# Compression branch: shorter main-pool slots, with separate edge tiles for the last 66-column stationary window

A Trainium2 kernel in Tile, reviewed for correctness before it was run.

## The reference

~~~python
import jax, jax.numpy as jnp
from jax import lax
import numpy as np
D_MODEL = 2048
BATCH = 1
SEQ = 512
DEPTH = 1
D_MIX = D_MODEL
D_CONV = D_MIX // 2
CONV_WIDTH = 3
N_HEADS = 8
HEAD_DIM = 128
D_ATTN = N_HEADS * HEAD_DIM
N_KV_HEADS = 2
GQA_GROUP = N_HEADS // N_KV_HEADS
D_KV = N_KV_HEADS * HEAD_DIM
N_BRANCH = 3
CMP_LEN = 32
CMP_STRIDE = 16
CMP_HIDDEN = 256
SLC_LEN = 64
N_SLC = 16
WINDOW = 512
Q_BLOCK = 128
ROPE_THETA = 10000.0
D_FF = 4 * D_MODEL
EPS = 1e-6
FORCE_BONUS = 1e4
D_IN = 3 * D_CONV + D_ATTN + 2 * N_BRANCH * D_KV + N_BRANCH * N_HEADS
kernel_name = "hybrid_shortconv_nsa_adaln_block"
def rms_norm(x, g):
    xf = x.astype(jnp.float32)
    y = xf * lax.rsqrt(jnp.mean(xf * xf, axis=-1, keepdims=True) + EPS)
    return (y * g.astype(jnp.float32)).astype(x.dtype)
def modulate(h, shift, scale):
    return h * (1 + scale[:, None, :]) + shift[:, None, :]
def rope_tables(seq):
    inv = ROPE_THETA ** (-jnp.arange(0, HEAD_DIM, 2, dtype=jnp.float32) / HEAD_DIM)
    ang = jnp.arange(seq, dtype=jnp.float32)[:, None] * inv[None, :]
    return jnp.cos(ang), jnp.sin(ang)
def apply_rope(x, cos, sin):
    xf = x.astype(jnp.float32)
    x1, x2 = jnp.split(xf, 2, axis=-1)
    c = cos[:, None, :]
    s = sin[:, None, :]
    return jnp.concatenate([x1 * c - x2 * s, x2 * c + x1 * s], axis=-1).astype(x.dtype)
def masked_softmax(s, mask):
    s = jnp.where(mask, s, jnp.finfo(jnp.float32).min)
    p = jax.nn.softmax(s, axis=-1)
    return jnp.where(mask, p, 0.0)
def split_points():
    sizes = [D_CONV, D_CONV, D_CONV, D_ATTN] + [D_KV] * (2 * N_BRANCH) + [N_BRANCH * N_HEADS]
    return [int(v) for v in np.cumsum(sizes)[:-1]]
def short_conv_mixer(u_b, u_c, u_h, conv_w, conv_b):
    v = u_c * u_h
    S = v.shape[1]
    vp = jnp.pad(v, ((0, 0), (CONV_WIDTH - 1, 0), (0, 0)))
    z = conv_b + sum(conv_w[k] * vp[:, k:k + S] for k in range(CONV_WIDTH))
    return u_b * z
def compress(kv, pe, w1, w2):
    S = kv.shape[2]
    n_cmp = (S - CMP_LEN) // CMP_STRIDE + 1
    idx = jnp.arange(n_cmp)[:, None] * CMP_STRIDE + jnp.arange(CMP_LEN)[None, :]
    blocks = kv[:, :, idx, :] + pe
    flat = blocks.reshape(blocks.shape[:3] + (CMP_LEN * HEAD_DIM,))
    return jax.nn.gelu(flat @ w1) @ w2
def nsa_attention(q, k_cmp, v_cmp, k_slc, v_slc, k_win, v_win, gates):
    B, _, S, _ = q.shape
    n_cmp = k_cmp.shape[2]
    n_slc = S // SLC_LEN
    top = min(N_SLC, n_slc)
    n_qb = S // Q_BLOCK
    scale = HEAD_DIM ** -0.5
    cmp_end = jnp.arange(n_cmp) * CMP_STRIDE + CMP_LEN - 1
    ci = jnp.arange(n_cmp)[:, None]
    sj = jnp.arange(n_slc)[None, :]
    cmp_to_slc = ((ci * CMP_STRIDE <= sj * SLC_LEN + SLC_LEN - 1)
                  & (ci * CMP_STRIDE + CMP_LEN - 1 >= sj * SLC_LEN)).astype(jnp.float32)
    k_blocks = k_slc.reshape(B, N_KV_HEADS, n_slc, SLC_LEN, HEAD_DIM)
    v_blocks = v_slc.reshape(B, N_KV_HEADS, n_slc, SLC_LEN, HEAD_DIM)
    pad = ((0, 0), (0, 0), (WINDOW, 0), (0, 0))
    k_wp = jnp.pad(k_win, pad)
    v_wp = jnp.pad(v_win, pad)
    bi = jnp.arange(B)[:, None, None, None]
    gi = jnp.arange(N_KV_HEADS)[None, :, None, None]
    blk_ids = jnp.arange(n_slc)[None, :]
    in_blk = jnp.arange(SLC_LEN)
    def one_block(qb):
        qs = qb * Q_BLOCK
        t = qs + jnp.arange(Q_BLOCK)
        qbk = lax.dynamic_slice_in_dim(q, qs, Q_BLOCK, axis=2).reshape(
            B, N_KV_HEADS, GQA_GROUP, Q_BLOCK, HEAD_DIM)
        s = jnp.einsum('bgrqd,bgnd->bgrqn', qbk, k_cmp).astype(jnp.float32) * scale
        p_cmp = masked_softmax(s, cmp_end[None, :] <= t[:, None])
        o_cmp = jnp.einsum('bgrqn,bgnd->bgrqd', p_cmp.astype(v_cmp.dtype), v_cmp)
        imp = jnp.einsum('bgrqn,nj->bgqj', p_cmp, cmp_to_slc)
        cur = (t // SLC_LEN)[:, None]
        valid = blk_ids * SLC_LEN <= t[:, None]
        forced = (blk_ids == 0) | (blk_ids == cur) | (blk_ids == cur - 1)
        score = jnp.where(valid, imp + jnp.where(forced, FORCE_BONUS, 0.0), -1.0)
        _, sel = lax.top_k(score, top)
        k_sel = k_blocks[bi, gi, sel].reshape(B, N_KV_HEADS, Q_BLOCK, top * SLC_LEN, HEAD_DIM)
        v_sel = v_blocks[bi, gi, sel].reshape(B, N_KV_HEADS, Q_BLOCK, top * SLC_LEN, HEAD_DIM)
        pos = (sel[..., None] * SLC_LEN + in_blk).reshape(B, N_KV_HEADS, Q_BLOCK, top * SLC_LEN)
        s = jnp.einsum('bgrqd,bgqkd->bgrqk', qbk, k_sel).astype(jnp.float32) * scale
        p = masked_softmax(s, (pos <= t[:, None])[:, :, None])
        o_slc = jnp.einsum('bgrqk,bgqkd->bgrqd', p.astype(v_sel.dtype), v_sel)
        kw = lax.dynamic_slice_in_dim(k_wp, qs, WINDOW + Q_BLOCK, axis=2)
        vw = lax.dynamic_slice_in_dim(v_wp, qs, WINDOW + Q_BLOCK, axis=2)
        kpos = (qs - WINDOW + jnp.arange(WINDOW + Q_BLOCK))[None, :]
        wmask = (kpos >= 0) & (kpos <= t[:, None]) & (kpos > t[:, None] - WINDOW)
        s = jnp.einsum('bgrqd,bgkd->bgrqk', qbk, kw).astype(jnp.float32) * scale
        p = masked_softmax(s, wmask)
        o_win = jnp.einsum('bgrqk,bgkd->bgrqd', p.astype(vw.dtype), vw)
        g = lax.dynamic_slice_in_dim(gates, qs, Q_BLOCK, axis=1).reshape(
            B, Q_BLOCK, N_KV_HEADS, GQA_GROUP, N_BRANCH).transpose(0, 2, 3, 1, 4)
        return g[..., 0:1] * o_cmp + g[..., 1:2] * o_slc + g[..., 2:3] * o_win
    out = lax.map(one_block, jnp.arange(n_qb))
    return out.transpose(1, 0, 4, 2, 3, 5).reshape(B, S, D_ATTN)
def setup_inputs(seed: int = 0) -> dict:
    key = jax.random.key(seed)
    ks = jax.random.split(key, 24)
    f32 = jnp.float32
    def nrm(k, shape, s):
        return jax.random.normal(k, shape, f32) * s
    L = DEPTH
    return {
        "x": nrm(ks[0], (BATCH, SEQ, D_MODEL), 1.0),
        "c": nrm(ks[1], (BATCH, D_MODEL), 1.0),
        "w_ada": nrm(ks[2], (L, D_MODEL, 6 * D_MODEL), 0.5 * D_MODEL ** -0.5),
        "b_ada": nrm(ks[3], (L, 6 * D_MODEL), 0.02),
        "norm1_g": 1.0 + nrm(ks[4], (L, D_MODEL), 0.02),
        "w_in": nrm(ks[5], (L, D_MODEL, D_IN), D_MODEL ** -0.5),
        "conv_w": nrm(ks[6], (L, CONV_WIDTH, D_CONV), CONV_WIDTH ** -0.5),
        "conv_b": nrm(ks[7], (L, D_CONV), 0.02),
        "cmp_pe_k": nrm(ks[8], (L, CMP_LEN, HEAD_DIM), 0.1),
        "cmp_pe_v": nrm(ks[9], (L, CMP_LEN, HEAD_DIM), 0.1),
        "cmp_w1_k": nrm(ks[10], (L, CMP_LEN * HEAD_DIM, CMP_HIDDEN), (CMP_LEN * HEAD_DIM) ** -0.5),
        "cmp_w2_k": nrm(ks[11], (L, CMP_HIDDEN, HEAD_DIM), CMP_HIDDEN ** -0.5),
        "cmp_w1_v": nrm(ks[12], (L, CMP_LEN * HEAD_DIM, CMP_HIDDEN), (CMP_LEN * HEAD_DIM) ** -0.5),
        "cmp_w2_v": nrm(ks[13], (L, CMP_HIDDEN, HEAD_DIM), CMP_HIDDEN ** -0.5),
        "gnorm_conv_g": 1.0 + nrm(ks[14], (L, D_CONV), 0.02),
        "gnorm_attn_g": 1.0 + nrm(ks[15], (L, D_ATTN), 0.02),
        "w_out": nrm(ks[16], (L, D_MIX, D_MODEL), D_MIX ** -0.5),
        "norm2_g": 1.0 + nrm(ks[17], (L, D_MODEL), 0.02),
        "w_ff1": nrm(ks[18], (L, D_MODEL, D_FF), D_MODEL ** -0.5),
        "w_ff2": nrm(ks[19], (L, D_FF, D_MODEL), D_FF ** -0.5),
        "normf_g": 1.0 + nrm(ks[20], (D_MODEL,), 0.02),
    }
def reference(x, c, w_ada, b_ada, norm1_g, w_in, conv_w, conv_b, cmp_pe_k, cmp_pe_v,
              cmp_w1_k, cmp_w2_k, cmp_w1_v, cmp_w2_v, gnorm_conv_g, gnorm_attn_g,
              w_out, norm2_g, w_ff1, w_ff2, normf_g):
    B, S, _ = x.shape
    cos, sin = rope_tables(S)
    mod_all = jnp.einsum('bd,ldm->lbm', jax.nn.silu(c), w_ada) + b_ada[:, None, :]
    cuts = split_points()
    def kv_heads(t, rope):
        t = t.reshape(B, S, N_KV_HEADS, HEAD_DIM)
        if rope:
            t = apply_rope(t, cos, sin)
        return t.transpose(0, 2, 1, 3)
    for l in range(DEPTH):
        sh1, sc1, g1, sh2, sc2, g2 = jnp.split(mod_all[l], 6, axis=-1)
        h = modulate(rms_norm(x, norm1_g[l]), sh1, sc1)
        u = h @ w_in[l]
        u_b, u_c, u_h, q, kc, vc, ksl, vsl, kwn, vwn, gl = jnp.split(u, cuts, axis=-1)
        y_conv = short_conv_mixer(u_b, u_c, u_h, conv_w[l], conv_b[l])
        q = apply_rope(q.reshape(B, S, N_HEADS, HEAD_DIM), cos, sin).transpose(0, 2, 1, 3)
        k_cmp = compress(kv_heads(kc, True), cmp_pe_k[l], cmp_w1_k[l], cmp_w2_k[l])
        v_cmp = compress(kv_heads(vc, False), cmp_pe_v[l], cmp_w1_v[l], cmp_w2_v[l])
        gates = jax.nn.sigmoid(gl.astype(jnp.float32)).astype(x.dtype).reshape(
            B, S, N_HEADS, N_BRANCH)
        y_attn = nsa_attention(q, k_cmp, v_cmp, kv_heads(ksl, True), kv_heads(vsl, False),
                               kv_heads(kwn, True), kv_heads(vwn, False), gates)
        mixed = jnp.concatenate([rms_norm(y_conv, gnorm_conv_g[l]),
                                 rms_norm(y_attn, gnorm_attn_g[l])], axis=-1)
        x = x + g1[:, None, :] * (mixed @ w_out[l])
        h = modulate(rms_norm(x, norm2_g[l]), sh2, sc2)
        x = x + g2[:, None, :] * (jnp.square(jax.nn.relu(h @ w_ff1[l])) @ w_ff2[l])
    return rms_norm(x, normf_g)
_drawn_inputs = setup_inputs
def setup_inputs(seed=0):
    import zlib
    import numpy as np
    out = dict(_drawn_inputs(seed))
    spreads = {}
    factors = {'norm1_g': 7.133,
     'conv_b': 191.53,
     'cmp_pe_k': 8.0,
     'cmp_pe_v': 13.234,
     'gnorm_conv_g': 112.316,
     'gnorm_attn_g': 109.901,
     'norm2_g': 18.091,
     'normf_g': 24.011}
    for name, (base, spread) in spreads.items():
        noise = np.random.default_rng([zlib.crc32(name.encode()), seed]).standard_normal(out[name].shape)
        drawn = base * np.exp(spread * noise) if base else spread * noise
        out[name] = __import__('jax').numpy.asarray(drawn.astype(out[name].dtype))
    for name, factor in factors.items():
        out[name] = (out[name] * factor).astype(out[name].dtype)
    return out
~~~

## The kernel before

This version passed the check below.

Parts that the change does not touch are left out, as marked.

~~~python
import math
from itertools import cycle
from contextlib import ExitStack
import concourse.bass as bass
import concourse.tile as tile
from concourse import mybir
from concourse._compat import with_exitstack
F32 = mybir.dt.float32
F32R = mybir.dt.float32r
BF16 = mybir.dt.bfloat16
AF = mybir.ActivationFunctionType
OP = mybir.AluOpType
AX = mybir.AxisListType
P = 128
T = 512
D = 2048
NK = D // P
HD = 128
NG = 2
NR = 4
NQ = T // P
NCMP = (T - 32) // 16 + 1
EPS = 1e-6
NEG = -1e30
SCALE = HD ** -0.5
BLOB = 1072
SLOT = 1032
NMAIN = 29
NSIDE = 7
NWA = 8
NBANK = 6
SLACK = 4.0
FAST = 395e3
V_BADA, V_N1, V_CW, V_CB, V_GC, V_GA, V_N2, V_NF, V_C, V_ID, V_END = \
    0, 96, 112, 136, 144, 152, 160, 176, 192, 208, 336
C_COS, C_SIN, C_MASK, C_CMASK, C_ROW, C_END = 0, 512, 1024, 1152, 1280, 1281
M_SH1, M_SC1, M_G1, M_SH2, M_SC2, M_G2 = range(6)
class Order:
    RATE = 340e3
    class Node:
        __slots__ = ("i", "eng", "call", "cost", "lag", "size", "preds", "succs", "late", "loose", "born",
                     "begin", "ready", "left", "lane", "slack", "table", "due")
    def __init__(self, tc, tag, count, passes=1):
        self.tc, self.tag, self.count, self.passes = tc, tag, count, passes
        self.lane, self.kept, self.slack, self.table = 0, set(), 0.0, 0
        self.due, self.waits = None, False
        self.nodes, self.past, self.seen, self.rings = [], {}, {}, {}
        self.outer, self.loose = set(), False
        for e in ("tensor", "vector", "scalar", "sync", "gpsimd"):
            setattr(self, e, Order.Engine(self, e, getattr(tc.nc, e)))
    class Engine:
        def __init__(self, order, name, real):
            self.order, self.name, self.real = order, name, real
        def __getattr__(self, op):
            def record(*args, **kw):
                self.order.record(self.name, op, getattr(self.real, op), args, kw)
            return record
    @staticmethod
    def extent(ap):
        pat = list(ap.ap)
        if ap.space == bass.MemoryType.DRAM:
            return ap.name, ap.offset, ap.offset + sum((n - 1) * abs(s) for s, n in pat)
        if ap.space == bass.MemoryType.PSUM:
            return ap.name, 0, T
        lo = ap.offset % pat[0][0] if pat[0][0] else ap.offset
        return ap.name, lo, lo + sum((n - 1) * abs(s) for s, n in pat[1:])
    @staticmethod
    def width(ap):
        n = 1
        for _, c in list(ap.ap)[1:]:
            n *= c
        return n
    def price(self, eng, op, out, ins, kw):
        n = Order.width(out)
        if "dma" in op:
            return (0.42 if eng == "sync" else 0.55), 0.0
        if eng == "tensor":
            if op == "matmul" and ins[0].dtype == F32:
                return max(0.25, n * 0.00182), 0.2
            return (0.109 if op == "transpose" else max(0.06, 0.0015 + n * 0.000453)), 0.2
        if eng == "scalar":
            aps = len(ins) - 1
# ... lines 83 to 93 left out
    def record(self, eng, op, real, args, kw):
# ... lines 95 to 126 left out
        for ap in ins:
            name, lo, hi = Order.extent(ap)
            if name in self.past:
                x.preds.update(i for i, w, a, b in self.past[name] if w and a <= hi and lo <= b)
        for ap in outs:
            name, lo, hi = Order.extent(ap)
            x.preds.update(i for i, w, a, b in self.past[name] if a <= hi and lo <= b)
            self.past[name] = [h for h in self.past[name] if not (lo <= h[2] and h[3] <= hi)]
            self.past[name].append((x.i, True, lo, hi))
        for ap in ins:
            name, lo, hi = Order.extent(ap)
            if name in self.past:
                self.past[name].append((x.i, False, lo, hi))
        x.preds.update(self.seen[ap.name][0] for ap in outs + ins if self.seen.get(ap.name))
        x.preds.discard(x.i)
# ... lines 142 to 144 left out
    def emit(self):
# ... lines 146 to 164 left out
        for _, i in sorted(best[1]):
            ins = self.tc.keep_in_program_order(nodes[i].call())
            if nodes[i].born:
                if prev is not None:
                    self.tc.add_manual_dep(
# ... lines 170 to 173 left out
    def plan(self, ideal, t, fixed):
# ... lines 175 to 203 left out
        while len(out) < len(nodes):
            best = None
            for e in free:
# ... lines 207 to 211 left out
                for x, k, q in c:
                    at = max(free[e], x.ready + x.slack, wire - 2.0 if x.size else 0.0)
                    if x.born:
                        last = max(rank[n] for n in x.born)
                        if last >= len(given):
                            continue
                        at = max(at, given[last])
                    if x.table and x.table != table:
                        at = max(at, free[e] + 1.28)
# ... lines 221 to 259 left out
def hybrid_layer(ctx: ExitStack, tc: tile.TileContext, a, out):
    nc = tc.nc
    PSUM = bass.MemoryType.PSUM
    consts = ctx.enter_context(tc.tile_pool(name="consts", bufs=1))
    small = ctx.enter_context(tc.tile_pool(name="small", bufs=4))
    mainp = ctx.enter_context(tc.tile_pool(name="mainp", bufs=NMAIN))
    dram = ctx.enter_context(tc.tile_pool(name="dram", bufs=1, space=bass.MemoryType.DRAM))
    front = ExitStack()
    attc = front.enter_context(tc.tile_pool(name="attc", bufs=1))
    stage = front.enter_context(tc.tile_pool(name="stage", bufs=2))
    def slot(dtype=F32, name="m"):
        return mainp.tile([P, SLOT], dtype, name=name, tag="m")
# ... lines 272 to 276 left out
    ts = [small.tile([P, T], F32, name="t", tag="t", bufs=5) for _ in range(5)]
    scr, temps = ts[0].bitcast(BF16), cycle(ts[1:])
    accums = cycle([small.tile([P, T], F32, name="sacc", tag="acc2k", bufs=2) for _ in range(2)])
    wraw = cycle([stage.tile([P, BLOB], F32, name="raw", bufs=3) for _ in range(3)])
    whl = cycle([[stage.tile([P, BLOB], F32R, name=n) for n in ("wh", "wl")] for _ in range(2)])
    accs = cycle([small.tile([P, 2], F32, name="acc") for _ in range(4)])
# ... lines 283 to 301 left out
    def weights(src, cols=1024, spare=False):
        raw = next(wraw)[:, :cols]
        nc.sync.dma_start(out=raw, in_=src)
        wh, wl = (slot(F32R, name="sw") for _ in range(2)) if spare else next(whl)
        wh, wl = wh[:, :cols], wl[:, :cols]
        nc.scalar.activation(wh, raw, AF.Copy)
        nc.vector.tensor_tensor(out=wl, in0=raw, in1=wh.bitcast(F32), op=OP.subtract)
        return wh, wl
    def split(dst, src):
        nc.scalar.activation(dst[:, 0], src, AF.Copy)
        nc.vector.tensor_tensor(out=dst[:, 1], in0=src, in1=dst[:, 0].bitcast(F32), op=OP.subtract)
    def mm3(ps, lh, ll, rh, rl, start, stop, more=False):
        nc.tensor.matmul(ps, lh, rh, start=start, stop=False, skip_group_check=more)
        nc.tensor.matmul(ps, lh, rl, start=False, stop=False, skip_group_check=more)
        nc.tensor.matmul(ps, ll, rh, start=False, stop=stop, skip_group_check=more)
    vec = consts.tile([P, V_END], F32, name="vec")
# ... lines 318 to 323 left out
    cst = attc.tile([P, C_END - C_MASK], F32, name="cst")
# ... lines 325 to 329 left out
    ones = consts.tile([P, P], F32, name="ones")
    nc.vector.memset(ones, 1.0)
    eps = consts.tile([P, 1], F32, name="eps")
    nc.vector.memset(eps, EPS)
    mod = consts.tile([P, 96], F32, name="mod")
    aff = consts.tile([P, 2 * NK], F32, name="aff")
    cs = [pair(name="cs") for _ in range(2)]
    sc = small.tile([P, NK], F32, name="sc")
# ... lines 338 to 341 left out
    nc.scalar.activation(small.tile([P, 1], F32, name="junk"), eps, AF.Sqrt)
# ... lines 343 to 372 left out
    def row_bcast(bank, total, width, dst):
        n = total.shape[-1]
        rs = small.tile([P, NQ], F32, name="rs")[:, :n]
# ... lines 376 to 378 left out
        if dst is not None:
            nc.scalar.activation(dst, ps[:, :n * P], AF.Copy)
        return ps
    def diagonal(v):
# ... lines 383 to 402 left out
    side = proj.enter_context(tc.tile_pool(name="side", bufs=NSIDE, reuse_waits="tile"))
    psp = proj.enter_context(tc.tile_pool(name="psp", bufs=8, space=PSUM))
    banks = cycle([psp.tile([P, T], F32, name="ps") for _ in range(8)])
# ... lines 406 to 423 left out
    for i in range(4):
        nc.scalar.activation(cs[i // 2][:, i % 2], spreads[i], AF.Copy)
    hs = []
    part = {}
# ... lines 428 to 430 left out
    def tokens(k, r):
        x = xs[k // 2][:, k % 2]
        if k < 3:
            nc.vector.scalar_tensor_tensor(out=x, in0=r, scalar=aff[:, k:k + 1], in1=x, op0=OP.mult, op1=OP.mult)
            h = side.tile([P, 2, T], F32R, name="h")
# ... lines 436 to 438 left out
        h = side.tile([P, 2, T], F32R, name="h") if k < NSIDE else pair(F32R, name="h_m")
        t = modulate(x, k, 0, M_SH1)
        nc.scalar.activation(h[:, 0], t, AF.Copy)
        return h, t
    def low(h, t, sh=None):
        if sh is None:
            nc.vector.tensor_tensor(out=h[:, 1], in0=t, in1=h[:, 0].bitcast(F32), op=OP.subtract)
        else:
            nc.vector.scalar_tensor_tensor(out=h[:, 1], in0=t, scalar=sh, in1=h[:, 0].bitcast(F32), op0=OP.add,
                                               op1=OP.subtract)
        hs.append(h)
    def rope(dst, ps):
# ... lines 451 to 459 left out
    def rope_split(dst, ps, scale):
        t = temp(name="rs2")
        yield from rope(t, ps)
        nc.scalar.activation(dst[:, 0], t, AF.Copy, scale=scale)
        yield 0.0
        nc.vector.scalar_tensor_tensor(out=dst[:, 1], in0=t, scalar=scale, in1=dst[:, 0].bitcast(F32),
                                           op0=OP.mult, op1=OP.subtract)
        yield 0.65
    kc, kwin = [], []
    kslc = [attc.tile([P, 2, 32 + T], F32R, name=f"kslc{g}") for g in range(NG)]
# ... lines 470 to 519 left out
    nc.scalar.activation(small.tile([P, 1], F32, name="junk"), eps, AF.Tanh)
# ... lines 521 to 524 left out
    low(*tokens(0, rs))
    nc.scalar.activation(rb, rs, AF.Copy)
    flow = work()
    clock, ready = 0.0, 0.0
    for s, (name, k) in enumerate(steps[:-1]):
        grp = 0 if name == "w_kv" else 1
        first = k == 0 or (k, grp) in ((3, 0), (8, 1))
        last = k == NK - 1 or (k, grp) in ((2, 0), (7, 1))
        if first:
            ps = [bank() for _ in range(8)]
        wh, wl = w
        cols = [slice(n * P, (n + 1) * P) for n in range(8)]
        if s < 3:
            for ww, j in ((wh, 0), (wl, 0), (wh, 1)):
                for n, c in enumerate(cols):
                    nc.tensor.matmul(ps[n], ww[:, c], hs[k][:, j], start=first and ww is wh and j == 0,
                                     stop=last and j == 1)
        else:
            for n, c in enumerate(cols):
                mm3(ps[n], wh[:, c], wl[:, c], hs[k][:, 0], hs[k][:, 1], first, last)
        ready = max(ready, clock) if s < 3 else ready
        ready += 5.6
        if s + 1 < len(steps):
# ... lines 548 to 553 left out
            if s < 3:
                w = blob(s + 1)
                clock += 1.2
        if last:
            for n in range(8):
                if k < 8:
                    if n % 2 == 0:
                        pp = pair(name="part")
                    part[grp, n] = pp[:, n % 2]
                    nc.scalar.activation(part[grp, n], ps[n], AF.Copy)
                else:
                    nc.vector.tensor_tensor(out=part[grp, n], in0=ps[n], in1=part[grp, n], op=OP.add)
                    clock += 0.7
            if k == NK - 1:
                part_done.add(grp)
                if grp == 0:
                    rest, flow = flow, keys()
        while clock < ready - 1.0:
            cost = next(flow, None)
            if cost is None:
                flow = rest
                continue
            clock += cost
        if s == 14:
            nc.sync.dma_start(out=cst, in_=a["cst"][:, C_MASK:])
            nc.sync.dma_start(out=rot, in_=a["cst"][:, C_COS:C_MASK].rearrange("p (a b) -> p a b", a=2))
    for cost in flow if flow is not rest else ():
        pass
    while turn[0] % 2:
        next(rest)
    both = [next(banks) for _ in range(8)]
    banks, others = cycle(both[:NBANK]), cycle(both[NBANK:])
    def other():
        return next(others)
    def more_ada(n):
        for _ in range(min(n, len(todo))):
            m, acc = todo.pop(0), next(accs)
            for i in range(2):
                w = ring[turn[0] % 4]
                turn[0] += 1
                order.slack = SLACK
                nc.sync.dma_start(out=w, in_=a["w_ada"][2 * m + i])
                order.slack = 0.0
                dot(w, i, acc)
            bias_in(m, acc)
    vc = [part[0, 2], part[0, 3]]
    background = []
    ahead = [w]
    def tick():
        if background:
            try:
                with lane(-1):
                    next(background[0])
            except StopIteration:
                background.pop(0)
    def project(src, tiles):
        ps = bank()
        for half in range(2):
            wh, wl = ahead.pop() if ahead else weights(src(half))
            for j in range(8):
                k = half * 8 + j
                s = slice(j * P, (j + 1) * P)
                mm3(ps, wh[:, s], wl[:, s], tiles[k][:, 0], tiles[k][:, 1], k == 0, k == NK - 1)
            tick()
            more_ada(1)
        return ps
    vcmp = attc.tile([P, NG, 2, P], F32R, name="vcmp")
    cw2 = pair(name="cw2").rearrange("p a b -> p (a b)")[:, :576]
    nc.sync.dma_start(out=cw2, in_=a["vec"][:, V_END:])
    def compress(which, src):
        pe = cw2[:, which * 32:which * 32 + 32]
        w2 = [cw2[:, 64 + (which * 2 + i) * P:64 + (which * 2 + i + 1) * P] for i in range(2)]
        parts = []
        for hf in range(2):
            t = slot(name="ct")
            nc.vector.memset(t[:, 1024:SLOT], 0.0)
            tv = t[:, :1024].rearrange("p (l g n) -> p l g n", g=NG, n=32)
            n = 32 - hf
            for g in range(NG):
                nc.vector.tensor_tensor(
                    out=tv[:, :, g, :n],
                    in0=src[g].rearrange("p (n l) -> p l n", l=16)[:, :, hf:],
                    in1=pe[:, hf * 16:hf * 16 + 16, None].to_broadcast([P, 16, n]), op=OP.add)
            if hf:
                nc.vector.memset(tv[:, :, :, 31:], 0.0)
            hi = slot(F32R, name="chi")
            lo = slot(F32R, name="clo")
            nc.scalar.activation(hi, t, AF.Copy)
            nc.vector.tensor_tensor(out=lo, in0=t, in1=hi.bitcast(F32), op=OP.subtract)
            parts.append((hi, lo))
            if hf:
                w = weights(a["cmp_w1"][which * 8], spare=True)
            yield
        pc = other()
        for blk in range(8):
            wh, wl = w
            hi, lo = parts[blk // 4]
            for j in range(4):
                l = blk * 4 + j
                s = slice(j * 256, (j + 1) * 256)
                m = slice((l % 16) * 64, (l % 16) * 64 + 66)
                mm3(pc[:66, :256], hi[:, m], lo[:, m], wh[:, s], wl[:, s], l == 0, l == 31)
            if blk < 7:
                w = weights(a["cmp_w1"][which * 8 + blk + 1], spare=True)
            yield
        hid = temp([P, 256], name="hid")[:64]
        tt = temp([P, 256], name="htt")[:64]
        nc.scalar.activation(hid, pc[:64, :256], AF.Copy)
        nc.vector.tensor_tensor(out=tt, in0=hid, in1=hid, op=OP.mult)
        nc.vector.tensor_scalar(tt, tt, 0.044715, 1.0, op0=OP.mult, op1=OP.add)
        nc.vector.tensor_tensor(out=tt, in0=tt, in1=hid, op=OP.mult)
        nc.scalar.activation(tt, tt, AF.Tanh, scale=math.sqrt(2.0 / math.pi))
        nc.vector.tensor_scalar(tt, tt, 1.0, 0.5, op0=OP.add, op1=OP.mult)
        nc.vector.tensor_tensor(out=hid, in0=hid, in1=tt, op=OP.mult)
        pt = other()
        for i in range(2):
            nc.tensor.transpose(pt[:, i * 64:i * 64 + 64], hid[:, i * P:(i + 1) * P], ident[:64, :64])
        hidt = temp([P, 2, NG, 32], name="hidt")
        nc.scalar.activation(hidt.rearrange("p i g n -> p (i g n)"), pt[:, :P], AF.Copy)
        yield
        if which == 0:
            pk = other()
            for i in range(2):
                nc.tensor.matmul(pk[:, :64], w2[i], hidt[:, i].rearrange("p g n -> p (g n)"),
                                 start=i == 0, stop=i == 1)
            for g in range(NG):
                split(kslc[g][:, :, :32], pk[:, g * 32:g * 32 + 32])
        else:
            pad = temp([P, 2, NG, P], name="hpad")
            nc.vector.memset(pad, 0.0)
            nc.vector.tensor_copy(pad[:, :, :, :32], hidt)
            for g in range(NG):
                pv = other()
                for i in range(2):
                    nc.tensor.matmul(pv[:, :P], pad[:, i, g], w2[i], start=i == 0, stop=i == 1)
                split(vcmp[:, g], pv[:, :P])
    background += [iter(range(3)), compress(0, kc), compress(1, vc)]
    ys = []
    sacc = None
    for j in range(8):
        if j % 2 == 0:
            ys.append(pair(name="y"))
        y = ys[-1][:, j % 2]
        got = []
        for i in range(3):
            n = 3 * j + i
            if n < 8:
                got.append(part[1, n])
            else:
                got.append(project(lambda h: a["w_conv"][2 * (n - 8) + h], hs))
        vz = pair(name="vz")
        v, z = vz[:, 0], vz[:, 1]
        cw = [vec[:, V_CW + t * 8 + j:V_CW + t * 8 + j + 1] for t in range(3)]
        if 3 * j >= 8:
            nc.scalar.activation(z, got[0], AF.Copy)
            got[0] = z
        nc.vector.tensor_tensor(out=v, in0=got[1], in1=got[0], op=OP.mult)
# ... lines 711 to 725 left out
    gates = attc.tile([P, NQ, NG, NR, 3], F32, name="gates")
    vv = {}
    for g in range(NG):
        pv = [bank() for _ in range(NQ)]
        for blk in range(4):
            wh, wl = weights(a["w_v"][g * 4 + blk], BLOB)
            more_ada(1)
            for j in range(4):
                k = blk * 4 + j
                s = slice(j * 268, (j + 1) * 268)
                for t in range(NQ):
                    c = slice(t * P, (t + 1) * P)
                    mm3(pv[t][:, :268], hs[k][:, 0, c], hs[k][:, 1, c], wh[:, s], wl[:, s],
                        k == 0, k == NK - 1)
            if g == 0 and blk == 1:
                with floating():
                    row_norm(other, sacc, 1024, rc)
                    nc.scalar.activation(small.tile([P, 1], F32, name="junk"), rc[:, 0:1], AF.Tanh)
        for t in range(NQ):
            if t % 2 == 0:
                vp = pair(F32R, name="vv").rearrange("p h (t c) -> p h t c", t=2)
            vv[g, t] = vp[:, :, t % 2]
            nc.scalar.activation(vv[g, t][:, 0], pv[t][:, :256], AF.Copy)
            nc.vector.tensor_tensor(out=vv[g, t][:, 1], in0=pv[t][:, :256],
                                    in1=vv[g, t][:, 0].bitcast(F32), op=OP.subtract)
            gt = gates[:, t, g].rearrange("p r b -> p (r b)")
            nc.scalar.activation(gt, pv[t][:, 256:268], AF.Tanh, scale=0.5)
# ... lines 753 to 775 left out
    for g in range(NG):
        pq = [bank() for _ in range(NR)]
        ks = list(range(NK)) if g == 0 else list(range(8, NK)) + [6, 7] + list(range(6))
        for i, k in enumerate(ks):
            if i % 2 == 0:
                wh, wl = weights(a["w_q"][g * 8 + k // 2])
                more_ada(1)
                tick()
            for n in range(NR):
                s = slice((k % 2 * NR + n) * P, (k % 2 * NR + n + 1) * P)
                mm3(pq[n], wh[:, s], wl[:, s], hs[k][:, 0], hs[k][:, 1], i == 0, i == NK - 1)
        for n in range(NR):
            if n % 2 == 0:
                rp = pair(name="qr")
            raws.append(rp[:, n % 2])
            nc.scalar.activation(raws[-1], pq[n], AF.Copy)
        if g == 0:
            background.append(between())
# ... lines 794 to 804 left out
    pa = att.enter_context(tc.tile_pool(name="pa", bufs=8, reuse_waits="tile"))
    pss = att.enter_context(tc.tile_pool(name="pss", bufs=3, space=PSUM, reuse_waits="tile"))
    psv = att.enter_context(tc.tile_pool(name="psv", bufs=1, space=PSUM, reuse_waits="tile"))
    psw = att.enter_context(tc.tile_pool(name="psw", bufs=2, space=PSUM, reuse_waits="tile"))
    pst = att.enter_context(tc.tile_pool(name="pst", bufs=2, space=PSUM, reuse_waits="tile"))
    ssq = attc.tile([P, NG, NQ], F32, name="ssq")
# ... lines 811 to 816 left out
    pws = cycle([psw.tile([P, T], F32, name="pw") for _ in range(2)])
    scores = cycle([pss.tile([P, T], F32, name="s") for _ in range(3)])
    turned = cycle([pst.tile([P, T], F32, name="pt") for _ in range(2)])
    pvs = cycle([psv.tile([P, T], F32, name="pv")])
    ps_ = cycle([pa.tile([P, T], F32, name="p") for _ in range(8)])
    tts = cycle([pa.tile([P, 2, T], F32R, name="tt", bufs=3) for _ in range(3)])
    pcs = cycle([attc.tile([P, NR + 3, 32], F32, name="pc", bufs=2) for _ in range(2)])
    srs = cycle([attc.tile([P, P], F32, name="sr")])
    cols4 = {n: cycle([small.tile([P, NR], F32, name=n) for _ in range(4)]) for n in ("nm", "sm", "cf", "rs")}
    def out_conv(m):
# ... lines 827 to 830 left out
        ps = next(pws)
        wh, wl = oc[m] if m < 2 else weights(a["w_oc"][m])
        with lane(2):
            for k in range(8):
                s = slice(k * P, (k + 1) * P)
                mm3(ps, wh[:, s], wl[:, s], mix[k][:, 0], mix[k][:, 1], k == 0, k == 7)
        x = x1[m // 2][:, m % 2]
        nc.vector.scalar_tensor_tensor(out=x, in0=ps, scalar=col(M_G1, m), in1=x, op0=OP.mult, op1=OP.add)
    def attention(g, qb):
        L = (qb + 1) * P
# ... lines 841 to 843 left out
        nc.vector.memset(pcx[:, NR:], 0.0)
        pc = pcx[:, :NR]
        cm = cmask[:, qb]
        for b in (1, 2):
# ... lines 848 to 852 left out
            for r in range(NR):
# ... lines 854 to 865 left out
                if o:
                    nc.vector.tensor_tensor(out=pc[:, r], in0=s[:, :o], in1=cm, op=OP.add)
                probs[b, r] = p
            nc.vector.reciprocal(cf, sm)
# ... lines 870 to 873 left out
        if L == T:
            s = next(scores)
            with lane(1):
                for r in range(NR):
                    q = qs[g * NR + r]
                    mm3(s[:, r * 32:r * 32 + 32], q[:, 0, qc], q[:, 1, qc], kslc[g][:, 0, :32],
                        kslc[g][:, 1, :32], True, True)
            nc.vector.tensor_tensor(out=pc, in0=s[:, :P].rearrange("p (r n) -> p r n", r=NR),
                                    in1=cm[:, None, :].to_broadcast([P, NR, 32]), op=OP.add)
        nm, sm, cf = (next(cols4[n]) for n in ("nm", "sm", "cf"))
        nc.vector.tensor_reduce(out=nm, in_=pc, axis=AX.X, op=OP.max, negate=True)
        nc.vector.tensor_tensor(out=pc, in0=pc, in1=nm[:, :, None].to_broadcast([P, NR, 32]), op=OP.add)
        nc.scalar.activation(pc, pc, AF.Exp)
        nc.vector.tensor_reduce(out=sm, in_=pc, axis=AX.X, op=OP.add)
        nc.vector.reciprocal(cf, sm)
        if qb == 0:
            nc.vector.scalar_tensor_tensor(out=cf, in0=cf, scalar=rowv, in1=gates[:, qb, g, :, 0],
                                           op0=OP.mult, op1=OP.mult)
        else:
            nc.vector.tensor_tensor(out=cf, in0=cf, in1=gates[:, qb, g, :, 0], op=OP.mult)
        nc.vector.tensor_tensor(out=pc, in0=pc, in1=cf[:, :, None].to_broadcast([P, NR, 32]), op=OP.mult)
        pv = next(pvs)
        for b in (1, 2):
            for kb in range(qb + 1):
# ... lines 898 to 902 left out
                v = vv[g, kb][:, :, (b - 1) * P:b * P]
                mm3(pv, v[:, 0], v[:, 1], tt[:, 0], tt[:, 1], b == 1 and kb == 0, b == 2 and kb == qb)
            if b == 1:
                pt = next(turned)
# ... lines 907 to 910 left out
                split(tt, pt)
                mm3(pv, vcmp[:, g, 0], vcmp[:, g, 1], tt[:, 0], tt[:, 1], False, False)
        sq = temp(name="sq")
        nc.scalar.activation(sq, pv, AF.Square)
        for r in range(NR):
            nc.scalar.activation(ya[g * NR + r][:, qc], pv[:, r * P:(r + 1) * P], AF.Copy)
        sr = next(srs)
        nc.vector.tensor_reduce(out=sr, in_=sq.rearrange("p (r t) -> p t r", r=NR), axis=AX.X, op=OP.add)
# ... lines 919 to 937 left out
    tot = small.tile([P, NQ], F32, name="tot")
# ... lines 939 to 961 left out
    ffp = ffn.enter_context(tc.tile_pool(name="ffp", bufs=2, reuse_waits="tile"))
    psf = ffn.enter_context(tc.tile_pool(name="psf", bufs=8, space=PSUM, reuse_waits="tile"))
    HT = T // 2
    rw = cycle([ffp.tile([P, 1024], F32, name="rw", bufs=6) for _ in range(6)])
    gt = cycle([ffp.tile([P, 2, 2, HT], F32R, name="gt", bufs=3) for _ in range(3)])
    gb = cycle([ffp.tile([P, 2, HT], F32R, name="gb", bufs=1)])
    p1s = cycle([ffp.tile([P, HT], F32, name="p1", bufs=3) for _ in range(3)])
    sg = {t: cycle([ffp.tile([P, 1024], d, name="sg", bufs=2) for _ in range(2)])
          for t, d in (("first", F32R), ("sums", F32), ("last", F32R))}
    hl = cycle([ffp.tile([P, 2, 1024], F32R, name="hl", bufs=3) for _ in range(3)])
    banks = cycle([psf.tile([P, T], F32, name="pf") for _ in range(8)])
    LO, HI = slice(0, HT), slice(HT, T)
# ... lines 974 to 984 left out
    def hilo(dst, src, minus=False):
        if minus:
            nc.scalar.activation(dst[0], src, AF.Copy, scale=-1.0)
            nc.vector.scalar_tensor_tensor(out=dst[1], in0=src, scalar=-1.0, in1=dst[0].bitcast(F32),
                                           op0=OP.mult, op1=OP.subtract)
        else:
            nc.scalar.activation(dst[0], src, AF.Copy)
            nc.vector.tensor_tensor(out=dst[1], in0=src, in1=dst[0].bitcast(F32), op=OP.subtract)
        return dst
    def square_into(sacc, xm, c, first):
# ... lines 995 to 1005 left out
    x1d = [dram.tile([P, 2, T], F32, name=f"x1d{i}") for i in range(NK // 2)]
    sacc = accum()
    pm = [bankf() for _ in range(8)]
    for k in range(8):
        wh, wl = oa[k] if k < 2 else hilo(hl_tile(), raw_blob(a["w_oa"][k]))
        for i in range(8):
            s = slice(i * P, (i + 1) * P)
            mm3(pm[i], wh[:, s], wl[:, s], mixa[k][:, 0], mixa[k][:, 1], k == 0, k == 7)
    for i in range(8):
        residual(pm[i][:, whole], i, whole)
# ... lines 1016 to 1018 left out
    for i in range(8):
# ... lines 1020 to 1028 left out
        kept.append(hilo(dst, raw_blob(a["w_oa2"][i])))
    def late_out(hf):
        ps = []
        for i in range(8):
            if i % 2 == 0:
                ps.append(bankf())
            wh, wl = kept[i]
            for k in range(8):
                s = slice(k * P, (k + 1) * P)
                mm3(ps[-1][:, halves[i % 2]], wh[:, s], wl[:, s], mixa[k][:, 0, halves[hf]],
                    mixa[k][:, 1, halves[hf]], k == 0, k == 7)
        for i in range(8):
            c = halves[hf]
            residual(ps[i // 2][:, halves[i % 2]], 8 + i, c)
            if i % 2:
# ... lines 1044 to 1050 left out
    def tsplit(dst, src):
        nc.scalar.activation(dst[:, :, 0], src, AF.Copy)
        nc.vector.tensor_tensor(out=dst[:, :, 1], in0=src, in1=dst[:, :, 0].bitcast(F32), op=OP.subtract)
    def sub(dst, x, y, op=OP.subtract):
        nc.vector.tensor_tensor(out=dst, in0=x, in1=y, op=op)
    def normed(kp, hf):
        c = halves[hf]
        x = x1[kp]
        t = temp((P, 2, HT), name="xr")
        nc.vector.tensor_tensor(out=t, in0=x[:, :, c], in1=r2[:, None, c].to_broadcast([P, 2, HT]),
                                op=OP.mult)
        for u in range(2):
            k = 2 * kp + u
            nc.scalar.activation(x[:, u, c], t[:, u], AF.Identity, scale=aff[:, NK + k:NK + k + 1],
                                 bias=col(M_SH2, k))
    def half_norm(hf, dst):
        with floating():
            row_norm(bankf, sacc, D, dst, 2 * hf, 2 * hf + 2)
    def low_tokens():
        for kp in range(8):
# ... lines 1071 to 1095 left out
    def operands(raw, minus=False):
# ... lines 1097 to 1108 left out
        yield hilo(hl_tile(), a22)
    def run(ps, w, toks, first, last, base=0, n=8, c=LO):
        wh, wl = w
        for k in range(n):
            s = slice((base + k) * P, (base + k + 1) * P)
            t = toks[k // 2][:, k % 2]
            mm3(ps[:, c], wh[:, s], wl[:, s], t[:, 0], t[:, 1], first and k == 0, last and k == n - 1, True)
    CHAIN = {B1: ("a", True, False), U6: ("b", True, False), T5: ("c", True, False),
             B2: ("a", False, True), T7: ("b", False, False), B3: ("c", False, True),
             T4: ("b", False, True)}
    gd = [[[dram.tile([P, 2, 2, HT], F32R, name=f"g{f}_{i}_{j}") for j in range(2)] for i in range(7)]
          for f in range(8)]
    g12d = [dram.tile([P, 2, 2, HT], F32R, name=f"g7_{j}") for j in range(2)]
# ... lines 1122 to 1136 left out
    def ff1(p):
# ... lines 1138 to 1140 left out
        for i, w in enumerate(operands(raw, True)):
            ch, first, last = CHAIN[i]
            if first:
                ps[ch] = bankf()
            run(ps[ch], w, tok[i], first, True)
            b = ps[ch][:, :HT]
            if i == B1:
                p1 = next(p1s)
                nc.scalar.activation(p1, b, AF.Copy)
            elif i == U6:
                sub(y[:, 1], p1, b)
# ... lines 1152 to 1167 left out
    NP = 3
# ... lines 1169 to 1199 left out
    def part(n):
        p, b, i, u, hf, first = plan[n]
        if hf == 0 and first:
            results[p, u] = bankf()
        run(results[p, u], made[stay.get(n, n)], tok[i], first, True, c=halves[hf])
        if i == B1:
            firsts[p, u] = spare[:, (2 * p + u) * HT:(2 * p + u + 1) * HT] if p < 2 \
                else next(p1s)
            nc.scalar.activation(firsts[p, u], results[p, u][:, LO], AF.Copy)
        for m in makes.get(n, ()):
            make(m)
# ... lines 1211 to 1226 left out
    ngate = consts.tile([P, NK], F32, name="ngate")
# ... lines 1228 to 1236 left out
    def final(m, c):
# ... lines 1238 to 1242 left out
        else:
            square_into(sacc, xm, c, m == (c == HI))
        nc.scalar.activation(xm, xm, AF.Copy, scale=vec[:, V_NF + m:V_NF + m + 1])
    lastsq = None
    def finish(hf):
        c = halves[hf]
        if hf:
            with floating():
                row_norm(bankf, sacc, D, rf, 2, 4)
            r = rf[:, None, c]
        else:
            rs = small.tile([P, NQ], F32, name="rs")[:, :2]
# ... lines 1255 to 1262 left out
        for k in range(NK // 2):
            xk = x1[k][:, :, c]
            y = xk if hf else slot(name="o")[:, :2 * HT].rearrange("p (a b) -> p a b", a=2)
            nc.vector.tensor_tensor(out=y, in0=xk, in1=r.to_broadcast([P, 2, HT]), op=OP.mult)
            (nc.scalar if k % 2 and hf == 0 else nc.sync).dma_start(out=out[hf, k], in_=y)
    def shared(mp):
        update(2 * mp, HI, base[mp])
# ... lines 1270 to 1281 left out
    def plain(q):
# ... lines 1283 to 1287 left out
        for b in (0, 3, 1, 2):
            dst = hl_tile() if b != 2 else [next(sg["last"]) for _ in range(2)]
            w[b] = hilo(dst, raw_blob(a["w_f2"][28 + q, b]))
        for hf, toks in ((1, (g12, tok[B3])), (0, (tok[B1], tok[B2]))):
            for u, blobs in ((0, (0, 3)), (1, (1, 2))):
                for j in range(2):
# ... lines 1294 to 1296 left out
                    m = 2 * (2 * q + j) + u
                    update(m, halves[hf], ps[:, :HT])
                    final(m, halves[hf])
            finish(hf)
    for f in range(8):
        for i in range(7):
# ... lines 1303 to 1305 left out
            if f == 0 and i == T5:
                residual_pairs()
        last = f == 7
        for q in range(3 if last else 4):
            raw = [raw_blob(a["w_f2"][4 * f + q, b]) for b in range(4)]
            ps = [{}, {}]
            for i, w in enumerate(operands(raw)):
                if f == 0 and q < 3 and i == B2:
                    residual_pairs()
                ch, first, end = CHAIN[i]
                for j in range(2):
                    mp = 2 * q + j
                    m = 2 * mp
                    if first:
                        ps[j][ch] = bankf()
                    run(ps[j][ch], w, tok[i], first, True, 4 * j, 4)
                    b = ps[j][ch][:, :HT]
                    if i == B1:
                        if f == 0:
                            nc.scalar.activation(base[mp], b, AF.Copy)
                        else:
                            sub(base[mp], b, base[mp], OP.add)
                        if last:
                            shared(mp)
                    elif i == U6:
# ... lines 1331 to 1333 left out
                    elif i == B2:
                        update(m, LO, b)
                        if last:
                            final(m, LO)
                    elif i == T7:
                        update(m + 1, HI, b)
                        if last:
                            final(m + 1, HI)
                    elif i == B3:
                        update(m, HI, b)
                        if last:
                            final(m, HI)
                    else:
                        update(m + 1, LO, b)
                        if last:
                            final(m + 1, LO)
    plain(3)
# ... lines 1351 to 1409 left out
OUT_SHAPE = (2, NK // 2, P, 2, T // 2)
def unpack(out):
    return out.transpose(0, 4, 1, 3, 2).reshape(1, T, D)
def kernel(**inputs):
# ... lines 1414 to 1419 left out
    args = {k[3:]: nc.dram_tensor(k, v.shape, mybir.dt.from_np(v.dtype), kind="ExternalInput").ap()
            for k, v in arrays.items()}
    out = nc.dram_tensor("out", OUT_SHAPE, F32, kind="ExternalOutput").ap()
# ... lines 1423 to 1427 left out
~~~

## The change

The main pool's slots shrink from 1032 to 1024 fp32 columns, which gives back 32 bytes per partition on each of 29 slots. Only the compression matmuls needed the extra columns, because their 66-wide stationary window runs past column 1024 when `l % 16 == 15`. Four small edge tiles (hi and lo for each half) now hold a copy of columns 960 to 1023 plus two columns zeroed once. The matmul loop takes the edge tiles for that last window and the main slots for every other one.

~~~diff
--- before.py
+++ after.py
@@ -23,9 +23,9 @@
 EPS = 1e-6
 NEG = -1e30
 SCALE = HD ** -0.5
 BLOB = 1072
-SLOT = 1032
+SLOT = 1024
 NMAIN = 29
 NSIDE = 7
 NWA = 8
 NBANK = 6
@@ -619,15 +619,18 @@
         return ps
     vcmp = attc.tile([P, NG, 2, P], F32R, name="vcmp")
     cw2 = pair(name="cw2").rearrange("p a b -> p (a b)")[:, :576]
     nc.sync.dma_start(out=cw2, in_=a["vec"][:, V_END:])
+    edges = [[attc.tile([P, 66], F32R, name="edge") for _ in range(2)] for _ in range(2)]
+    for e in edges:
+        for x in e:
+            nc.vector.memset(x[:, 64:].bitcast(F32), 0.0)
     def compress(which, src):
         pe = cw2[:, which * 32:which * 32 + 32]
         w2 = [cw2[:, 64 + (which * 2 + i) * P:64 + (which * 2 + i + 1) * P] for i in range(2)]
         parts = []
         for hf in range(2):
             t = slot(name="ct")
-            nc.vector.memset(t[:, 1024:SLOT], 0.0)
             tv = t[:, :1024].rearrange("p (l g n) -> p l g n", g=NG, n=32)
             n = 32 - hf
             for g in range(NG):
                 nc.vector.tensor_tensor(
@@ -639,8 +642,11 @@
             hi = slot(F32R, name="chi")
             lo = slot(F32R, name="clo")
             nc.scalar.activation(hi, t, AF.Copy)
             nc.vector.tensor_tensor(out=lo, in0=t, in1=hi.bitcast(F32), op=OP.subtract)
+            last = edges[hf]
+            nc.scalar.activation(last[0][:, :64], t[:, 960:], AF.Copy)
+            nc.vector.tensor_tensor(out=last[1][:, :64], in0=t[:, 960:], in1=last[0][:, :64].bitcast(F32), op=OP.subtract)
             parts.append((hi, lo))
             if hf:
                 w = weights(a["cmp_w1"][which * 8], spare=True)
             yield
@@ -651,9 +657,10 @@
             for j in range(4):
                 l = blk * 4 + j
                 s = slice(j * 256, (j + 1) * 256)
                 m = slice((l % 16) * 64, (l % 16) * 64 + 66)
-                mm3(pc[:66, :256], hi[:, m], lo[:, m], wh[:, s], wl[:, s], l == 0, l == 31)
+                ch, cl = (hi[:, m], lo[:, m]) if l % 16 < 15 else edges[blk // 4]
+                mm3(pc[:66, :256], ch, cl, wh[:, s], wl[:, s], l == 0, l == 31)
             if blk < 7:
                 w = weights(a["cmp_w1"][which * 8 + blk + 1], spare=True)
             yield
         hid = temp([P, 256], name="hid")[:64]
~~~

## The check

The check is the build for the chip, then a run in the instruction-level simulator with its race detector on. The run must end, and the outputs must be finite and agree with the reference within bounds. The ways it can end:

A. it passes
B. a data race: two accesses to the same memory (SBUF, PSUM or DRAM) that nothing orders, a PSUM bank conflict among them
C. a semaphore race: a wait that different increments can meet, or an increment or clear that is not ordered with a wait and can change what the wait sees
D. deadlock or hang: instructions wait on each other for ever, whether the build finds the cycle, the simulator stops, or the run times out
E. NaN or inf turns up in an output or on the way
F. wrong values: finite, but they differ from the reference by more than the check allows
G. a read of memory that was never written or still holds another tile's data, or an access out of bounds
H. the build refuses the kernel: no space, an operand or instruction that the hardware rules do not allow, or a check of the builder such as low-precision accumulation
I. the chip stops the program with an error

## The review, before the run

**Slots of the new tiles (least trusted).** The four edge tiles come from `attc.tile([P, 66], F32R, name="edge")`, called four times. The pool is `tc.tile_pool(name="attc", bufs=1)`. No `tag=` or `bufs=` is given, so all four share one tag and that tag has one slot.

The file's own habits confirm the rule:
- `pcs` makes two tiles in this same pool and writes `name="pc", bufs=2`.
- `kslc` uses distinct names, `f"kslc{g}"`.
- `wraw` makes three tiles in a two-buffer pool and says `bufs=3`.
- The DRAM pool with `bufs=1` numbers its names, as in `f"x1d{i}"`.

The demand is four tiles live together against a supply of one.
- `edges[0][0]` takes the slot at its memset.
- The next instruction, the memset of `edges[0][1]`, is that tile's first write. It needs the slot released.
- The release waits for every accessor of `edges[0][0]`: the memset, the copy and the subtract in `compress(0)`, the matmuls at `l == 15`, and then the copy, subtract and matmuls of `compress(1)`.

Those accessors cannot finish without the second tile.
- In `compress(0)`, the third matmul of `mm3` at `l == 15` reads `edges[0][1]` as `ll`.
- `pc` is complete only after that matmul. `hid`, the transposes into `pt` and the rest of `compress(0)` follow from it.
- `compress(1)` comes later in the background list and takes its banks from the same two-bank `others` cycle, so its reads of `edges[0][0]` sit behind that work.

The cycle is: memset of `edges[0][1]`, release of `edges[0][0]`, `compress(1)` matmul, `compress(0)` result, `edges[0][1]`. Tiles three and four queue behind it.

Reordering does not help. `emit` wraps calls in `keep_in_program_order`. If the memsets are pinned on the Vector queue, the blocked one also holds back the `tensor_tensor` adds that fill `t`. `Order` is built with a single tag and count, and the visible `born` logic gives no sign of a limit on `edge`. The slot allocator should find the deadlock during the build.

**Window indices.** Safe. For `l % 16 == 14` the window is 896 to 962, inside 1024. `l = 15` falls in `blk` 3 and picks `edges[0]`. `l = 31` falls in `blk` 7 and picks `edges[1]`. This matches `last = edges[hf]`.

**Edge contents.** Safe by intent. `t[:, 960:]` is 64 columns once `SLOT` is 1024. The copy comes after the `hf` memset of `tv[:, :, :, 31:]`. Columns 64 and 65 stay zero, since later writes touch only `[:, :64]`. They feed rows 64 and 65 of `pc`, and only `pc[:64, :256]` is read.

**Reuse across the two `compress` calls.** Were there four slots, Tile would order the second copy after the first call's matmuls as a write after read.

**Other users of the slot width.** The visible ones fit. `weights(..., spare=True)` asks for 1024 columns. The 1072-column blobs use the `stage` tiles. The `"o"` slots use 512. `hi`, `lo` and `t` are all 1024 wide, so the full-tile copy and subtract agree and cover only written columns.

**Space.** The main pool gives back 29 × 32 = 928 bytes per partition. One edge slot costs 264 bytes before padding, and four would cost 1056.

**Dtypes.** The memset goes through `bitcast(F32)` on an F32R tile, and zero is exact in both. A check on how F32R operands are produced could object, but slot allocation is expected to fail before any such later check.

**Numerics and PSUM.** `start` is still only at `l == 0` and `stop` at `l == 31`. The bank and the accumulation group are unchanged, and the edge copies round as the main `hi` and `lo` do.

Chances: A 4%, B 0.5%, C 0.5%, D 90%, E 0.5%, F 1%, G 1%, H 2%, I 0.5%.

Forecast: D

## The result

The version deadlocked.

~~~text
DeadlockException: Deadlock detected!
Tile edge_179 (needed by I-270, InstMemset from kernel.py::100) is waiting for a slot of tag 'edge' (without tag= or offset=, a tile's tag is its name) of pool 'attc' (bufs=1); all of that tag's slots are held by edge_178.
If the tiles on a line above must be live at the same time, raise bufs= for their tag or give some of them another tag.
  line 1430, in kernel: with tile.TileContext(nc) as tc:
~~~

## The repair

A later version passed the same check. Against the failing version:

~~~diff
--- before.py
+++ after.py
@@ -614,19 +614,19 @@
                 k = half * 8 + j
                 s = slice(j * P, (j + 1) * P)
                 mm3(ps, wh[:, s], wl[:, s], tiles[k][:, 0], tiles[k][:, 1], k == 0, k == NK - 1)
             tick()
             more_ada(1)
         return ps
     vcmp = attc.tile([P, NG, 2, P], F32R, name="vcmp")
     cw2 = pair(name="cw2").rearrange("p a b -> p (a b)")[:, :576]
     nc.sync.dma_start(out=cw2, in_=a["vec"][:, V_END:])
-    edges = [[attc.tile([P, 66], F32R, name="edge") for _ in range(2)] for _ in range(2)]
+    edges = [[attc.tile([P, 66], F32R, name=f"edge{i}{j}") for j in range(2)] for i in range(2)]
     for e in edges:
         for x in e:
             nc.vector.memset(x[:, 64:].bitcast(F32), 0.0)
     def compress(which, src):
         pe = cw2[:, which * 32:which * 32 + 32]
         w2 = [cw2[:, 64 + (which * 2 + i) * P:64 + (which * 2 + i + 1) * P] for i in range(2)]
         parts = []
         for hf in range(2):
             t = slot(name="ct")
~~~

## Why

**The fault.** One line makes four tiles that must all be live together, on a tag with one slot:

`edges = [[attc.tile([P, 66], F32R, name="edge") for _ in range(2)] for _ in range(2)]`

No `tag=` or `bufs=` is given. The message states the rule: without `tag=` or `offset=`, a tile's tag is its name. All four tiles therefore have tag `edge`, and `attc` was opened with `bufs=1`. The demand is four and the supply is one.

**Code order.** The two loops after that line write the tiles with `nc.vector.memset(x[:, 64:].bitcast(F32), 0.0)`, first `edges[0][0]`, then `edges[0][1]`, then the two tiles of `edges[1]`. The accesses inside `compress` come later. `compress(0, kc)` runs to its end before `compress(1, vc)`, because `tick` advances `background[0]` until it ends and then pops it. The last accesses of `edges[0][0]` are thus in `compress(1)`.

**Who waits for whom.**
- A tile takes its slot at its first write, and tiles of one tag are first written in code order. The first holder is `edges[0][0]`.
- The next memset is the first write of `edges[0][1]` and needs the same slot.
- The slot is released only after every accessor of `edges[0][0]`. These include the `l == 15` matmuls of `compress(1)`, which read it as `lh`.
- Those matmuls write a `pc` taken from the two banks of `others`. `compress(0)` used both: one for its own `pc` and then `pk`, the other for `pt`. The later uses of both banks come after the read of `pc` into `hid`, so both depend on a finished `pc`.
- `pc` in `compress(0)` is finished only after the third matmul of `mm3` at `l == 15`, which reads `edges[0][1]` as `ll`.

So `edges[0][0]` cannot be released before `edges[0][1]` has a slot, and `edges[0][1]` cannot have one before that release. This is the reported shape: an `InstMemset` needs an `edge` tile, and all slots of the tag are held by another `edge` tile. The first pair already closes the cycle, so the reported pair should be `edges[0][0]` and `edges[0][1]`. The message gives tile numbers only and does not name list positions.

**The repair.** It changes one line. `name=f"edge{i}{j}"` gives four names, hence four tags with one slot each in the `bufs=1` pool. Replacing `_` with `i` and `j` only supplies the numbers for the names. This is a cure: no check is switched off, the four tiles now have separate memory, and the later version passed the whole check, values included. Keeping the name and writing `bufs=4` should do the same; not run.

**What has nothing to do with it.** `SLOT = 1024`, the removed memset of `t[:, 1024:SLOT]`, the two copies of columns 960 to 1023, and the choice of `ch, cl` are all unchanged in the passing version. The `bitcast(F32)` memset on an F32R tile is unchanged too and was accepted.

**Not settled.** The message cites `kernel.py::100`, which falls in the left-out body of `record`. That suggests that the memset went through `Order`. The cycle does not need this, since it closes through data and bank reuse alone. Nor do the runs show whether the change saves space at the tightest point. The main pool gives back 29 × 32 = 928 bytes per partition, and four edge tiles take 4 × 264 = 1056 before padding, in a pool that belongs to `front`.

## On a chip

Nothing of this version would reach a chip: the message comes from the exit of `tile.TileContext` during the build, so there is no program to run. The fault is still a real one, because four tiles that are needed together cannot share one slot. This rests on the tool message and the code.

## The review in hindsight

The review was right in letter and in cause. The step that decided it was counting live tiles against slots: "The demand is four tiles live together against a supply of one." It read the tag from the missing `tag=`, and checked that reading against the file's own habits, such as `name="pc", bufs=2` in the same pool and the numbered `f"x1d{i}"` in another pool with `bufs=1`. The repair uses the same numbered-name form.

It did not stop at the shortage. It asked whether the first tile could be released early, found its last readers in `compress(1)`, and found that `compress(0)` cannot finish without the second tile. That separates a deadlock from a mere wait.

The part on `keep_in_program_order` was conditional and not needed. The doubt about F32R operands, left at a small chance, was closed by the passing version.

## What to carry to other kernels

When a change makes several tiles in a loop or comprehension, count how many must be live at once and compare that with the `bufs` of their tag; without `tag=` or `offset=`, the tag is the name. Then find the last access of the first tile: if reaching it needs a later tile of the same tag that has to wait for the first tile's slot, the build will report a deadlock. Distinct names gave each tile its own slot here, and the message also offers raising `bufs=` for the tag.
